# A change to a kernel

A Trainium2 kernel in Tile. Each change is traced through the code before it is run; then its result is given, and at the end why.

## The inputs

From the reference program:

~~~python
D_MODEL = 1024
BATCH = 1
SEQ = 1024
DEPTH = 1
DEC_BATCH = 8
DEC_SEQ = 8
PAST_LEN = 8192
PAGE_SIZE = 128
D_MIX = D_MODEL
POOL_WIDTH = D_MIX // 2
POOL_WINDOWS = (2, 4, 8, 16)
POOL_GROUPS = len(POOL_WINDOWS)
POOL_GROUP_DIM = POOL_WIDTH // POOL_GROUPS
POOL_BUF = max(POOL_WINDOWS) - 1
GLA_WIDTH = D_MIX - POOL_WIDTH
GLA_HEADS = 4
GLA_DV = GLA_WIDTH // GLA_HEADS
GLA_DK = GLA_DV // 2
GLA_KEY_WIDTH = GLA_HEADS * GLA_DK
GLA_RANK = 16
GLA_TAU = 16.0
GLA_CHUNK = 64
LN_EPS = 1e-5
RMS_EPS = 1e-6
DEEPNORM_ALPHA = (2.0 * DEPTH) ** 0.25
DEEPNORM_BETA = (8.0 * DEPTH) ** -0.25
SPLITS = (POOL_WIDTH, POOL_WIDTH, GLA_KEY_WIDTH, GLA_KEY_WIDTH, GLA_WIDTH, GLA_WIDTH, GLA_RANK)
D_IN = sum(SPLITS)
SPLIT_IDX = [int(i) for i in np.cumsum(SPLITS)[:-1]]
kernel_name = "hybrid_pool_gla_deepnorm_step"
_first_inputs = setup_inputs
_narrow_inputs = setup_inputs
~~~

The reference program's inputs, by name, type and shape:

~~~text
x_prompt: float32 [1, 1024, 1024]
x_sample: float32 [8, 8, 1024]
state_pool: float32 [1, 8, 15, 512]
state_gla: float32 [1, 8, 4, 64, 128]
w_in: float32 [1, 1024, 2576]
w_pool_map: float32 [1, 4, 128, 128]
pool_scale: float32 [1, 512]
w_gla_a2: float32 [1, 16, 256]
b_gla_a: float32 [1, 256]
gla_norm_g: float32 [1, 512]
w_out: float32 [1, 1024, 1024]
ln_g: float32 [1, 1024]
ln_b: float32 [1, 1024]
~~~

## The kernel

This version passes the check below.

~~~python
from contextlib import ExitStack
import concourse.bass as bass
import concourse.tile as tile
from concourse import mybir
from concourse._compat import with_exitstack
F32 = mybir.dt.float32
FR = mybir.dt.float32r
I32 = mybir.dt.int32
ALU = mybir.AluOpType
AF = mybir.ActivationFunctionType
AX = mybir.AxisListType
PSUM = bass.MemoryType.PSUM
D = 1024
NP = 1024
NS = 64
NT = NP + NS
CH = [(0, 384), (384, 384), (768, 320)]
NB = 8
HIST = 15
SEG = 8
ALPHA = 2.0 ** 0.25
LN_EPS = 1e-5
RMS_EPS = 1e-6
TAU = 16.0
LIMIT = 60.0
EXT2 = HIST + 256 + NB * (HIST + SEG)
EXP_LN = "natural_log_exp_and_others"
def chunk_of(tok):
    for i, (o, n) in enumerate(CH):
        if o <= tok < o + n:
            return i, tok - o
    raise ValueError(tok)
class Body:
    def __init__(self, tc, io, flag, safe):
        self.tc, self.nc, self.io, self.flag, self.safe = tc, tc.nc, io, flag, safe
        self.u = "s" if safe else "f"
        self.side = []
    def pool(self, name, bufs=1, side="left", space=None):
        kw = {"space": space} if space is not None else {"side": side}
        cm = self.tc.tile_pool(name=f"{name}{self.u}", bufs=bufs, **kw)
        p = cm.__enter__()
        self.cms[name] = cm
        return p
    def close(self, name):
        self.cms.pop(name).__exit__(None, None, None)
    def split(self, hi, lo, raw):
        self.nc.scalar.activation(hi.bitcast(FR), raw, AF.Copy)
        self.nc.vector.tensor_tensor(lo.bitcast(FR), raw, hi, op=ALU.subtract)
    def mm3(self, ps, ahi, alo, bhi, blo, first, last):
        nc = self.nc
        nc.tensor.matmul(ps, ahi.bitcast(FR), bhi.bitcast(FR), start=first, stop=False)
        nc.tensor.matmul(ps, ahi.bitcast(FR), blo.bitcast(FR), start=False, stop=False)
        nc.tensor.matmul(ps, alo.bitcast(FR), bhi.bitcast(FR), start=False, stop=last)
    def run_side(self, n=1):
        for _ in range(n):
            if not self.side:
                return
            self.side.pop(0)()
    def emit(self):
        self.cms = {}
        tc, nc, io, safe = self.tc, self.nc, self.io, self.safe
        const = self.pool("const")
        hlp = self.pool("hl", 3)
        rawp = self.pool("raw", 2)
        vmp = self.pool("vm", 10)
        xp = self.pool("xc", 1, "right")
        psp = self.pool("psp", 2, space=PSUM)
        psg = self.pool("psg", 6, space=PSUM)
        self.psp, self.psg, self.vmp, self.hlp, self.xp = psp, psg, vmp, hlp, xp
        ident = const.tile([128, 128], F32, name="ident")
        mask = const.tile([128, 128], F32, name="mask")
        smask = const.tile([NS, NS], F32, name="smask")
        bmask = const.tile([NS, NB], F32, name="bmask")
        wmap = const.tile([128, 2, 4, 128], F32, name="wmap")
        hist = const.tile([128, 4, NB, HIST], F32, name="hist")
        corr = const.tile([128, 4, 16], F32, name="corr")
        vecs = const.tile([128, 10], F32, name="vecs")
        wa2 = const.tile([16, 256], F32, name="wa2")
        eps = const.tile([128, 2], F32, name="eps")
        dec = const.tile([128, 2, 16], F32, name="dec")
        npool = const.tile([128, 4, 9, HIST], F32, name="npool")
        self.ident, self.mask, self.smask, self.bmask, self.dec = ident, mask, smask, bmask, dec
        self.eps, self.wmap, self.hist, self.corr, self.npool = eps, wmap, hist, corr, npool
        self.scale, self.norm, self.bias = vecs[:, 0:4], vecs[:, 4:8], vecs[:, 8:10]
        self.ones = const.tile([128, 128], F32, name="ones")
        ones = self.ones
        if safe:
            self.B = self.pool("bs").tile([128, 2, NT], F32, name="Bs")
        ep = self.pool("ep", 1)
        et = self.pool("et", 2)
        wmr = ep.tile([128, 4, 128], F32, name="wmr")
        onesf = ep.tile([128, 128], F32, name="onesf")
        wvp = self.pool("wv", 1, "right")
        xt = [xp.tile([128, 2, 8, CH[i][1]], F32, tag=f"xc{i}", name=f"xc{i}") for i in range(3)]
        wv = [wvp.tile([128, 2, 8, 264], F32, name=f"wv{i}") for i in range(2)]
        raws = {}
        def load_piece(what, i, k0, step):
            n = 264 if what == "v" else CH[i][1]
            if what == "v":
                t = rawp.tile([128, 4, n], F32, tag="raw", name="raw")
            else:
                t = hlp.tile([128, 4, n], F32, tag="hl", name="hl")
            for k in range(0, 4, step):
                src = io["wv"][i, :, k0 + k:k0 + k + step] if what == "v" else io[f"xt{i}"][:, k0 + k:k0 + k + step]
                nc.sync.dma_start(t[:, k:k + step], src)
            raws[what, i, k0] = t
        def split_piece(what, i, k0, step):
            t = raws.pop((what, i, k0))
            dst = wv[i] if what == "v" else xt[i]
            for k in range(0, 4, step):
                self.split(dst[:, 0, k0 + k:k0 + k + step], dst[:, 1, k0 + k:k0 + k + step], t[:, k:k + step])
        load_piece("v", 0, 0, 2)
        load_piece("x", 0, 0, 2)
        load_piece("v", 0, 4, 2)
        load_piece("x", 0, 4, 2)
        load_piece("x", 1, 0, 4)
        for t, nm in ((vecs, "vecs"), (wa2, "w_a2"), (ident, "ident"), (mask, "mask"), (smask, "smask"),
                      (bmask, "bmask"), (onesf, "ones"), (wmr, "w_map"), (hist, "hist"), (corr, "corr")):
            nc.gpsimd.dma_start(t, io[nm])
        rst = ep.tile([128, 384], F32, name="rst")
        rst2 = ep.tile([128, 320], F32, name="rst2")
        nc.gpsimd.dma_start(rst, io["rst"])
        nc.gpsimd.dma_start(rst2, io["rst2"])
        nc.gpsimd.memset(eps[:, 0:1], RMS_EPS)
        nc.gpsimd.memset(eps[:, 1:2], LN_EPS)
        nc.scalar.preload_act_table_set(EXP_LN)
        order = [("k", 0), ("k", 1), ("q", 0), ("q", 1)]
        order += [("u", g) for g in range(4)] + [("gp", g) for g in range(4)] + [("gg", g) for g in range(4)]
        base = {"u": 0, "gp": 4, "q": 8, "k": 10, "gg": 12}
        wt = {}
        def load_w(i):
            if i < 16:
                t = rawp.tile([128, 8, 128], F32, tag="raw", name="raw")
                nc.sync.dma_start(t, io["wm"][base[order[i][0]] + order[i][1]])
            else:
                t = rawp.tile([128, 1024], F32, tag="raw", name="raw")
                nc.sync.dma_start(t, io["w_out"][i - 16])
            raws["w", i] = t
        def split_w(i):
            t = hlp.tile([128, 2, 8, 128] if i < 16 else [128, 2, 1024], F32, tag="hl", name="hl")
            self.split(t[:, 0], t[:, 1], raws.pop(("w", i)))
            wt[i] = t
        self.v = {}
        fat = {}
        EQ = EK = None
        if not safe:
            EQ = ep.tile([128, 2, NT], F32, name="EQ")
            EK = ep.tile([128, 2, NT], F32, name="EK")
        tiles = [(0, 0, 128), (0, 128, 128), (0, 256, 128), (1, 0, 128), (1, 128, 128), (1, 256, 128),
                 (2, 0, 128), (2, 128, 128), (2, 256, 64)]
        def v_group(t, half):
            c, o, n = tiles[t]
            ps = psp.tile([128, 512], F32, tag="p", name="psv")
            for k in range(8):
                self.mm3(ps[:n, :264], xt[c][:, 0, k, o:o + n], xt[c][:, 1, k, o:o + n],
                         wv[half][:, 0, k], wv[half][:, 1, k], k == 0, k == 7)
            if half == 0:
                self.v[t] = vmp.tile([128, 4, 128], F32, tag="vm", name="vm")
                fat[t] = et.tile([128, 16], F32, tag="fa", bufs=4, name="fa")
            nc.scalar.activation(self.v[t][:n, 2 * half:2 * half + 2], ps[:n, :256], AF.Copy)
            nc.vector.tensor_copy(fat[t][:n, 8 * half:8 * half + 8], ps[:n, 256:264])
        def g_steps(c):
            o, n = CH[c]
            st = {}
            def s1():
                ps = psg.tile([16, 512], F32, tag="g", name="psfa")
                for t in range(3 * c, 3 * c + 3):
                    _, to, tn = tiles[t]
                    nc.tensor.transpose(ps[:, to:to + tn], fat[t][:tn], ident[:tn, :tn])
                st["fa"] = et.tile([16, 384], F32, tag="faT", name="faT")
                nc.vector.tensor_copy(st["fa"][:, :n], ps[:, :n])
            def s2(p):
                ps = psg.tile([128, 512], F32, tag="g", name="psgl")
                nc.tensor.matmul(ps[:, :n], wa2[:, p * 128:(p + 1) * 128], st["fa"][:, :n], start=True, stop=True)
                ab = et.tile([128, 384], F32, tag="ab", name="ab")
                mn = et.tile([128, 384], F32, tag="mn", name="mn")
                bb = et.tile([128, 384], F32, tag="bb", name="bb")
                b = self.bias[:, p:p + 1]
                nc.scalar.activation(ab[:, :n], ps[:, :n], AF.Abs, bias=b)
                nc.vector.tensor_scalar(mn[:, :n], ps[:, :n], b, 0.0, op0=ALU.add, op1=ALU.min)
                nc.scalar.activation(ab[:, :n], ab[:, :n], AF.Exp, scale=-1.0)
                nc.scalar.activation(ab[:, :n], ab[:, :n], AF.Ln, bias=1.0)
                nc.vector.tensor_tensor(mn[:, :n], mn[:, :n], ab[:, :n], op=ALU.subtract)
                dst = self.B[:, p, o:o + n] if safe else bb[:, :n]
                nc.vector.tensor_tensor_scan(dst, (rst if c < 2 else rst2)[:, :n], mn[:, :n], 0.0,
                                             op0=ALU.mult, op1=ALU.add)
                if not safe:
                    nc.vector.tensor_scalar(dst, dst, -LIMIT * TAU, None, op0=ALU.max)
                    nc.scalar.activation(EQ[:, p, o:o + n], dst, AF.Exp, scale=1.0 / TAU)
                    nc.scalar.activation(EK[:, p, o:o + n], dst, AF.Exp, scale=-1.0 / TAU)
            def s3():
                for i in range(3):
                    if c < 2:
                        e = o + 128 * i + 127
                        if safe:
                            nc.scalar.activation(dec[:, :, 3 * c + i], self.B[:, :, e], AF.Exp, scale=1.0 / TAU)
                        else:
                            nc.vector.tensor_copy(dec[:, :, 3 * c + i], EQ[:, :, e])
                src = self.B if safe else EQ
                if c == 2:
                    parts = [(dec[:, :, 6:8], src[:, :, 895:1024:128]), (dec[:, :, 8:16], src[:, :, 1031:NT:8])]
                    for d, s in parts:
                        if safe:
                            nc.scalar.activation(d, s, AF.Exp, scale=1.0 / TAU)
                        else:
                            nc.vector.tensor_copy(d, s)
            return [s1, lambda: s2(0), lambda: s2(1), s3]
        split_piece("v", 0, 0, 2)
        split_piece("x", 0, 0, 2)
        load_piece("v", 1, 0, 4)
        load_piece("x", 1, 4, 4)
        split_piece("v", 0, 4, 2)
        split_piece("x", 0, 4, 2)
        load_piece("v", 1, 4, 4)
        load_piece("x", 2, 0, 4)
        later = {
            (0, 0, 0): [("s", "v", 1, 0), ("s", "x", 1, 0)],
            (0, 0, 1): [("l", "x", 2, 4), ("s", "v", 1, 4)],
            (0, 1, 0): [("s", "x", 1, 4), ("w", 0)],
            (0, 1, 1): [("s", "x", 2, 0), ("w", 1)],
            (1, 0, 0): [("s", "x", 2, 4)],
            (2, 1, 0): [("sw", 0), ("w", 2)],
        }
        for c in range(3):
            for half in range(2):
                for i, t in enumerate(range(3 * c, 3 * c + 3)):
                    v_group(t, half)
                    for op in later.get((c, half, i), ()):
                        if op[0] == "s":
                            split_piece(*op[1:], 4)
                        elif op[0] == "l":
                            load_piece(*op[1:], 4)
                        elif op[0] == "w":
                            load_w(op[1])
                        else:
                            split_w(op[1])
                    if i != 0:
                        self.run_side()
            self.side += g_steps(c)
        self.close("wv")
        if not safe:
            self.side.append(self.emit_flag)
        kq = self.pool("kq", 1, "right")
        self.K = kq.tile([128, 2, NT], F32, name="K")
        self.Q = kq.tile([128, 2, NT], F32, name="Q")
        self.poolst = {}
        def group(i, c):
            kind, m = order[i]
            o, n = CH[c]
            ps = psp.tile([128, 512], F32, tag="p", name="psm")
            for k in range(8):
                self.mm3(ps[:, :n], wt[i][:, 0, k], wt[i][:, 1, k], xt[c][:, 0, k], xt[c][:, 1, k], k == 0, k == 7)
            src = ps[:, :n]
            if kind == "k":
                if safe:
                    nc.vector.tensor_copy(self.K[:, m, o:o + n], src)
                else:
                    nc.vector.tensor_tensor(self.K[:, m, o:o + n], src, EK[:, m, o:o + n], op=ALU.mult)
            elif kind == "q":
                if safe:
                    nc.vector.tensor_scalar(self.Q[:, m, o:o + n], src, 0.125, None, op0=ALU.mult)
                else:
                    nc.vector.scalar_tensor_tensor(self.Q[:, m, o:o + n], src, 0.125, EQ[:, m, o:o + n],
                                                   op0=ALU.mult, op1=ALU.mult)
            elif kind == "u":
                self.side += self.pool_steps(m, c, src)
            elif kind == "gp":
                sg = self.sgp.tile([128, 384], F32, tag="sg", name="sg")
                nc.scalar.activation(sg[:, :n], src, AF.Silu)
                pm = self.pmix[:, m, o:o + n]
                nc.vector.tensor_tensor(pm, pm, sg[:, :n], op=ALU.mult)
            else:
                sg = self.sgp.tile([128, 384], F32, tag="sg", name="sg")
                nc.scalar.activation(sg[:, :n], src, AF.Silu)
                for t in range(3 * c, 3 * c + 3):
                    _, to, tn = tiles[t]
                    pg = self.v[t][:, m, :tn]
                    nc.vector.scalar_tensor_tensor(pg, sg[:, to:to + tn], self.norm[:, m:m + 1], pg,
                                                   op0=ALU.mult, op1=ALU.mult)
        def unit(i, per_group):
            for c in range(3):
                group(i, c)
                if c == 0:
                    split_w(i + 1)
                    load_w(i + 3)
                self.run_side(per_group)
        for i in range(4):
            unit(i, 2)
        self.run_side(99)
        self.split(wmap[:, 0], wmap[:, 1], wmr)
        nc.scalar.activation(ones.bitcast(FR), onesf, AF.Copy)
        self.close("et")
        self.close("ep")
        pmp = self.pool("pm", 1)
        self.sgp = self.pool("sg", 1 if safe else 2)
        self.pmix = pmp.tile([128, 4, NT], F32, name="pmix")
        self.glp = self.pool("gl", 1)
        self.ptp = self.pool("pt", 2, "right")
        self.S = None
        slots = {}
        for c in range(9):
            steps = self.gla_steps(c)
            at = [2 * c, 2 * c + 1, 2 * c + 3] if c < 8 else [16, 17, 18, 19, 20]
            for w, step in zip(at, steps):
                slots.setdefault(w, []).insert(0, step)
        for i in range(4, 16):
            if i == 14:
                assert not slots
                self.run_side(99)
                nc.gpsimd.dma_start(io["o_npool"], npool)
                for name in ["gl", "pt", "kq"]:
                    self.close(name)
                lnp = self.pool("ln", 1)
                lng = lnp.tile([128, 2, D], F32, name="lng")
                nc.gpsimd.dma_start(lng[:, 0], io["ln_g"].partition_broadcast(128))
                nc.gpsimd.dma_start(lng[:, 1], io["ln_b"].partition_broadcast(128))
            for c in range(3):
                gi = (i - 4) * 3 + c
                group(i, c)
                if c == 0:
                    split_w(i + 1)
                    load_w(i + 3)
                if c == 1 and i == 15:
                    split_w(17)
                for step in slots.pop(gi, ()):
                    step()
                self.run_side(2)
        split_w(18)
        wo_a = xp.tile([128, 3, 2, 1024], F32, tag="xc0", name="wo_a")
        wo_b = xp.tile([128, 2, 2, 1024], F32, tag="xc1", name="wo_b")
        wo = {k: wt[16 + k] for k in range(3)}
        wraw = {}
        for k in range(3, 8):
            wo[k] = wo_a[:, k - 3] if k < 6 else wo_b[:, k - 6]
            wraw[k] = (lnp.tile([128, D], F32, tag="hh", bufs=3, name="wr") if k < 6
                       else rawp.tile([128, D], F32, tag="raw", name="wr"))
            nc.sync.dma_start(wraw[k], io["w_out"][k])
        mixt = {}
        xres = {}
        def load_res(t):
            n = tiles[t][2]
            xres[t] = lnp.tile([128, D], F32, tag="xr", bufs=2, name="xr")
            nc.sync.dma_start(xres[t][:n], io["x"][t * 128:t * 128 + n])
        def split_mix(t):
            n = tiles[t][2]
            m = lnp.tile([128, 8, 2, n], F32, tag="mx", bufs=2, name="mx")
            for h, src in ((0, self.pmix[:, :, t * 128:t * 128 + n]), (1, self.v[t][:, :, :n])):
                hi, lo = m[:, 4 * h:4 * h + 4, 0], m[:, 4 * h:4 * h + 4, 1]
                nc.scalar.activation(hi.bitcast(FR), src, AF.Copy)
                nc.vector.tensor_tensor(lo.bitcast(FR), src, hi, op=ALU.subtract)
            mixt[t] = m
        def out_tile(t):
            n = tiles[t][2]
            m = mixt.pop(t)
            ps = [psp.tile([128, 512], F32, tag="p", name="pso0"), psg.tile([128, 512], F32, tag="g", name="pso1")]
            for k in range(8):
                for h in range(2):
                    w = wo[k][:, :, h * 512:(h + 1) * 512]
                    if n == 128:
                        self.mm3(ps[h], m[:, k, 0], m[:, k, 1], w[:, 0], w[:, 1], k == 0, k == 7)
                    else:
                        both = (ps[h], m[:, k].rearrange("p a t -> p (a t)").bitcast(FR), w[:, 0].bitcast(FR))
                        rest = (ps[h][:n], m[:, k, 0].bitcast(FR), w[:, 1].bitcast(FR))
                        if k == 0:
                            nc.tensor.matmul(*both, start=True, stop=False)
                            nc.tensor.matmul(*rest, start=False, stop=False)
                        else:
                            nc.tensor.matmul(*rest, start=False, stop=False)
                            nc.tensor.matmul(*both, start=False, stop=k == 7)
            hh = lnp.tile([128, D], F32, tag="hh", bufs=3, name="hh")
            x = xres.pop(t)
            st = lnp.tile([128, 2, 6], F32, tag="st", bufs=2, name="st")
            if n < 128:
                lo = lnp.tile([NS, D], F32, name="lores")
                for h in range(2):
                    nc.scalar.activation(lo[:, h * 512:(h + 1) * 512], ps[h][64:128], AF.Copy)
                nc.vector.scalar_tensor_tensor(x[:n], x[:n], ALPHA, lo, op0=ALU.mult, op1=ALU.add)
            for h in range(2):
                s = slice(h * 512, (h + 1) * 512)
                nc.vector.scalar_tensor_tensor(hh[:n, s], x[:n, s], ALPHA if n == 128 else 1.0, ps[h][:n],
                                               op0=ALU.mult, op1=ALU.add)
                nc.vector.bn_stats(st[:n, h], hh[:n, s])
            mv = lnp.tile([128, 4], F32, tag="mv", bufs=2, name="mv")
            nc.vector.bn_aggr(mv[:n, 0:2], st[:n])
            nc.scalar.activation(mv[:n, 2:3], mv[:n, 1:2], AF.Ln, bias=eps[:n, 1:2])
            nc.scalar.activation(mv[:n, 3:4], mv[:n, 2:3], AF.Exp, scale=-0.5)
            nc.vector.tensor_scalar(hh[:n], hh[:n], mv[:n, 0:1], mv[:n, 3:4], op0=ALU.subtract, op1=ALU.mult)
            eng = nc.gpsimd if t < 7 else nc.vector
            eng.tensor_tensor(hh[:n], hh[:n], lng[:n, 0], op=ALU.mult)
            eng.tensor_tensor(hh[:n], hh[:n], lng[:n, 1], op=ALU.add)
            nc.sync.dma_start(io["o_y"][t * 128:t * 128 + n], hh[:n])
        load_res(0)
        load_res(1)
        split_mix(0)
        for k in range(3, 8):
            self.split(wo[k][:, 0], wo[k][:, 1], wraw[k])
        nc.scalar.preload_act_table_set(EXP_LN)
        for t in range(9):
            if t + 1 < 9:
                split_mix(t + 1)
            out_tile(t)
            if t + 2 < 9:
                load_res(t + 2)
        for name in ["ln", "sg", "pm"]:
            self.close(name)
        if safe:
            self.close("bs")
        for name in ["vm", "raw", "hl", "const", "xc", "psg", "psp"]:
            self.close(name)
    def emit_flag(self):
        nc = self.nc
        mn = self.flag.tile([128, 1], F32, name="mn1")
        nc.vector.tensor_reduce(mn, self.dec, axis=AX.XY, op=ALU.min)
        ps = self.psg.tile([1, 512], F32, tag="g", name="psfl")
        nc.tensor.transpose(ps[:, :128], mn, self.ident)
        m2 = self.flag.tile([1, 2], F32, name="m2")
        nc.vector.tensor_reduce(m2[:, 0:1], ps[:, :128], axis=AX.X, op=ALU.min)
        nc.vector.tensor_scalar(m2[:, 1:2], m2[:, 0:1], FLAG_MIN, None, op0=ALU.is_lt)
        self.flag_i = self.flag.tile([1, 1], I32, name="flag_i")
        nc.vector.tensor_copy(self.flag_i, m2[:, 1:2])
    def pool_steps(self, g, c, src):
        nc, pt = self.nc, self.ptp
        o, n = CH[c]
        w = 2 ** (g + 1)
        width = HIST + n if c < 2 else EXT2
        ue = pt.tile([128, EXT2], F32, tag="ue", bufs=2, name="ue")
        np_ = n if c < 2 else 256
        prev = self.poolst.get(g)
        if prev is None:
            nc.gpsimd.memset(ue[:, :HIST], 0.0)
        else:
            nc.vector.tensor_copy(ue[:, :HIST], prev[:, 384:384 + HIST])
        self.poolst[g] = ue
        nc.scalar.activation(ue[:, HIST:HIST + np_], src[:, :np_], AF.Copy)
        segs = None
        if c == 2:
            segs = ue[:, HIST + 256:].rearrange("p (b s) -> p b s", b=NB)
            nc.scalar.activation(segs[:, :, HIST:], src[:, np_:].rearrange("p (b s) -> p b s", b=NB), AF.Copy)
            nc.gpsimd.tensor_copy(segs[:, :, :HIST], self.hist[:, g])
            nc.gpsimd.tensor_copy(self.npool[:, g, 0], ue[:, 256:256 + HIST])
            nc.gpsimd.tensor_copy(self.npool[:, g, 1:], segs[:, :, SEG:])
        cur = ue
        for s in range(g + 1):
            d = 2 ** s
            nxt = pt.tile([128, EXT2], F32, tag="ws", bufs=2, name="ws")
            lo = 2 * d - 1
            nc.vector.tensor_tensor(nxt[:, lo:width], cur[:, lo:width], cur[:, lo - d:width - d], op=ALU.add)
            cur = nxt
        if c == 0:
            nc.vector.tensor_tensor(cur[:, HIST:HIST + 16], cur[:, HIST:HIST + 16], self.corr[:, g], op=ALU.mult)
        hl = pt.tile([128, 2, 384], F32, tag="pdhl", bufs=1 if self.safe else 2, name="pdhl")
        pd = pt.tile([128, 384], F32, tag="pd", bufs=1, name="pd")
        nc.vector.scalar_tensor_tensor(pd[:, :np_], cur[:, HIST:HIST + np_], 1.0 / w, ue[:, HIST:HIST + np_],
                                       op0=ALU.mult, op1=ALU.subtract)
        if c == 2:
            cs = cur[:, HIST + 256:EXT2].rearrange("p (b s) -> p b s", b=NB)
            nc.vector.scalar_tensor_tensor(pd[:, np_:n].rearrange("p (b s) -> p b s", b=NB), cs[:, :, HIST:],
                                           1.0 / w, segs[:, :, HIST:], op0=ALU.mult, op1=ALU.subtract)
        self.split(hl[:, 0, :n], hl[:, 1, :n], pd[:, :n])
        def step():
            ps = self.psg.tile([128, 512], F32, tag="g", name="psmap")
            self.mm3(ps[:, :n], self.wmap[:, 0, g], self.wmap[:, 1, g], hl[:, 0, :n], hl[:, 1, :n], True, True)
            nc.scalar.activation(self.pmix[:, g, o:o + n], ps[:, :n], AF.Copy, scale=self.scale[:, g:g + 1])
        return [lambda: None, step]
    def gla_steps(self, c):
        nc, gl = self.nc, self.glp
        sample = c == 8
        t0, n = (128 * c, 128) if not sample else (NP, NS)
        K, Q = self.K[:, :, t0:t0 + n], self.Q[:, :, t0:t0 + n]
        msk = self.smask if sample else self.mask
        st = {}
        rows = [slice(0, 64), slice(64, 128)]
        def g_tile(name):
            return self.psg.tile([128, 512], F32, tag="g", name=name)
        def s1():
            Kst, Qi = K, Q
            am = gl.tile([128, 4, 128], F32, tag="am", bufs=1 if self.safe else 2, name="am")
            st["am"] = am
            if self.safe:
                Kst, Qi = self.safe_scores(c, am, t0, n, sample)
            st["Qi"] = Qi
            pk = g_tile("pskt")
            for p in range(2):
                nc.tensor.transpose(pk[:n, p * 128:(p + 1) * 128], Kst[:, p], self.ident)
            if not self.safe:
                pa = [g_tile("psa0"), g_tile("psa1")]
                for h in range(4):
                    r, p = rows[h % 2], h // 2
                    nc.tensor.matmul(pa[h % 2][:n, p * n:(p + 1) * n], K[r, p], Q[r, p], start=True, stop=True)
            kt = gl.tile([128, 256], F32, tag="kt", bufs=1 if self.safe else 2, name="kt")
            nc.scalar.activation(kt[:n], pk[:n, :256], AF.Copy)
            st["kt"] = kt
            if not self.safe:
                for e in range(2):
                    nc.vector.tensor_tensor(am[:n, e::2, :n], pa[e][:n, :2 * n].rearrange("s (p t) -> s p t", p=2),
                                            msk[:n, :n].unsqueeze(1).broadcast_to([n, 2, n]), op=ALU.mult)
            if sample:
                s0 = self.hlp.tile([128, 2, NB, 128], F32, tag="hl", name="s0")
                nc.sync.dma_start(s0, self.io["s0"])
                st["s0"] = s0
                qb = gl.tile([128, 2, NB, 2, SEG], F32, name="qb")
                nc.gpsimd.memset(qb, 0.0)
                for p in range(2):
                    for h in range(2):
                        nc.vector.tensor_copy(qb[rows[h], p, :, h, :],
                                              Qi[rows[h], p].rearrange("k (b s) -> k b s", b=NB))
                st["qb"] = qb
        def s2():
            v, am, kt = self.v[c], st["am"], st["kt"]
            if not sample:
                pp = g_tile("psp_")
                for h in range(4):
                    p = h // 2
                    nc.tensor.matmul(pp[rows[h % 2], p * 128:(p + 1) * 128], kt[:, h * 64:(h + 1) * 64], v[:, h],
                                     start=True, stop=True)
                po = [g_tile("pso0"), g_tile("pso1")]
                for h in range(4):
                    p, r = h // 2, rows[h % 2]
                    dst = po[h % 2][:, p * 128:(p + 1) * 128]
                    if c > 0:
                        nc.tensor.matmul(dst, self.S[r, p], st["Qi"][r, p], start=True, stop=False)
                    nc.tensor.matmul(dst, v[:, h], am[:, h], start=c == 0, stop=True)
                sn = self.S if self.safe and c > 0 else gl.tile([128, 2, 128], F32, tag="S", bufs=1 if self.safe else 2, name="S")
                ppv = pp[:, :256].rearrange("k (p v) -> k p v", p=2)
                db = self.dec[:, :, c:c + 1].broadcast_to([128, 2, 128])
                if c == 0:
                    if self.safe:
                        nc.vector.tensor_copy(sn, ppv)
                    else:
                        nc.vector.tensor_tensor(sn, ppv, db, op=ALU.mult)
                elif self.safe:
                    nc.vector.tensor_tensor(sn, self.S, db, op=ALU.mult)
                    nc.vector.tensor_tensor(sn, sn, ppv, op=ALU.add)
                else:
                    nc.vector.tensor_tensor(sn, ppv, self.S, op=ALU.add)
                    nc.vector.tensor_tensor(sn, sn, db, op=ALU.mult)
                self.S = sn
                if c == 7:
                    nc.gpsimd.dma_start(self.io["o_sp"], sn)
            else:
                po = g_tile("pso_")
                pov = po[:, :256].rearrange("v (p b h s) -> v p b h s", p=2, b=NB, h=2)
                for p in range(2):
                    for b in range(NB):
                        o = p * 128 + b * 16
                        nc.tensor.matmul(po[:, o:o + 16], st["s0"][:, p, b],
                                         st["qb"][:, p, b].rearrange("k h s -> k (h s)"),
                                         start=p == 0 and b == 0, stop=False)
                for h in range(4):
                    nc.tensor.matmul(pov[:, h // 2, :, h % 2], v[:n, h],
                                     am[:n, h, :n].rearrange("s (b t) -> s b t", b=NB), start=False, stop=h == 3)
            st["po"] = po
            nn = 4 * n
            hl = gl.tile([128, 2, 512], F32, tag="sqhl", bufs=1, name="sqhl")
            sq = gl.tile([128, 512], F32, tag="sq", bufs=1, name="sq")
            if sample:
                nc.scalar.activation(sq[:, :nn], po[:, :nn], AF.Square)
            else:
                for e in range(2):
                    nc.scalar.activation(sq[:, e * 256:(e + 1) * 256], po[e][:, :256], AF.Square)
            self.split(hl[:, 0, :nn], hl[:, 1, :nn], sq[:, :nn])
            st["hl"] = hl
        def s2b(q):
            v, kt, s0 = self.v[c], st["kt"], st["s0"]
            km = gl.tile([NS, 4, 256], F32, name="km")
            nc.vector.tensor_tensor(km, kt[:n].unsqueeze(1).broadcast_to([NS, 4, 256]),
                                    self.bmask[:, 4 * q:4 * q + 4].unsqueeze(2).broadcast_to([NS, 4, 256]),
                                    op=ALU.mult)
            for p in range(2):
                pp = g_tile("pss")
                for b in range(4):
                    for h in range(2):
                        nc.tensor.matmul(pp[rows[h], b * 128:(b + 1) * 128],
                                         km[:, b, (2 * p + h) * 64:(2 * p + h + 1) * 64], v[:n, 2 * p + h],
                                         start=True, stop=True)
                sv = s0[:, p, 4 * q:4 * q + 4]
                pv = pp.rearrange("k (b v) -> k b v", b=4)
                db = self.dec[:, p, 8 + 4 * q:12 + 4 * q].unsqueeze(2).broadcast_to([128, 4, 128])
                if self.safe:
                    nc.vector.tensor_tensor(sv, sv, db, op=ALU.mult)
                    nc.vector.tensor_tensor(sv, sv, pv, op=ALU.add)
                else:
                    nc.vector.tensor_tensor(sv, sv, pv, op=ALU.add)
                    nc.vector.tensor_tensor(sv, sv, db, op=ALU.mult)
            if q == 1:
                nc.gpsimd.dma_start(self.io["o_ss"], s0)
        def s3():
            nn = 4 * n
            hl, po = st["hl"], st["po"]
            pm = g_tile("psms")
            for i in range(2):
                nc.tensor.matmul(pm[:, :nn], self.ones.bitcast(FR), hl[:, i, :nn].bitcast(FR), start=i == 0, stop=i == 1)
            rs = gl.tile([128, 512], F32, tag="rs", bufs=1, name="rs")
            nc.scalar.preload_act_table_set(EXP_LN)
            nc.scalar.activation(rs[:, :nn], pm[:, :nn], AF.Ln, bias=self.eps[:, 0:1])
            nc.scalar.activation(rs[:, :nn], rs[:, :nn], AF.Exp, scale=-0.5)
            page = self.vmp.tile([128, 4, 128], F32, tag="vm", name="vm")
            if not sample:
                for e in range(2):
                    nc.vector.tensor_tensor(page[:, e::2], po[e][:, :256].rearrange("v (p t) -> v p t", p=2),
                                            rs[:, e * 256:(e + 1) * 256].rearrange("v (p t) -> v p t", p=2),
                                            op=ALU.mult)
            else:
                for h in range(4):
                    pov = po[:, :256].rearrange("v (p b h s) -> v p b h s", p=2, b=NB, h=2)
                    rsv = rs[:, :256].rearrange("v (p b h s) -> v p b h s", p=2, b=NB, h=2)
                    nc.vector.tensor_tensor(page[:, h, :n].rearrange("v (b s) -> v b s", b=NB),
                                            pov[:, h // 2, :, h % 2], rsv[:, h // 2, :, h % 2], op=ALU.mult)
            self.v[c] = page
        if sample:
            return [s1, s2, lambda: s2b(0), lambda: s2b(1), s3]
        return [s1, s2, s3]
    def safe_scores(self, c, am, t0, n, sample):
        nc, gl = self.nc, self.glp
        B = self.B[:, :, t0:t0 + n]
        K, Q = self.K[:, :, t0:t0 + n], self.Q[:, :, t0:t0 + n]
        seg = SEG if sample else n
        rows = [slice(0, 64), slice(64, 128)]
        shape = [128, 2, 128]
        def blk(ap, w):
            return ap.rearrange("k p (b s) -> k p b s", s=w)
        def t_(nm):
            return gl.tile(shape, F32, tag=nm, name=nm)[:, :, :n]
        ql, kl = t_("ql"), t_("kl")
        dd = ql
        tmp = gl.tile([128, 4, 128], F32, tag="rs", name="lt")
        lev, first, h = 0, True, seg // 2
        while True:
            if h >= 1:
                w = 2 * h
                r = blk(B, w)[:, :, :, h - 1:h]
                for p in range(2):
                    nc.vector.tensor_tensor(blk(dd, w)[:, p], blk(B, w)[:, p],
                                            r[:, p].broadcast_to([128, n // w, w]), op=ALU.subtract)
                nc.vector.tensor_scalar(kl, dd, 0.0, None, op0=ALU.max)
                nc.vector.tensor_scalar(ql, dd, 0.0, None, op0=ALU.min)
                nc.scalar.activation(ql, ql, AF.Exp, scale=1.0 / TAU)
                nc.vector.tensor_tensor(ql, ql, Q, op=ALU.mult)
                nc.scalar.activation(kl, kl, AF.Exp, scale=-1.0 / TAU)
                nc.vector.tensor_tensor(kl, kl, K, op=ALU.mult)
                q_, k_ = ql, kl
            else:
                q_, k_ = Q, K
            pa = [self.psg.tile([128, 512], F32, tag="g", name=f"psl{e}") for e in range(2)]
            for hd in range(4):
                rr, p = rows[hd % 2], hd // 2
                nc.tensor.matmul(pa[hd % 2][:n, p * n:(p + 1) * n], k_[rr, p], q_[rr, p], start=True, stop=True)
            ml = gl.tile([128, 128], F32, tag="lv", bufs=1, name="lv")
            nc.gpsimd.dma_start(ml, self.io["lvs" if sample else "lvp"][:, lev])
            mb = ml[:n, :n].unsqueeze(1).broadcast_to([n, 2, n])
            dst = am if first else tmp
            for e in range(2):
                nc.vector.tensor_tensor(dst[:n, e::2, :n], pa[e][:n, :2 * n].rearrange("s (p t) -> s p t", p=2), mb,
                                        op=ALU.mult)
            if not first:
                nc.vector.tensor_tensor(am[:n, :, :n], am[:n, :, :n], tmp[:n, :, :n], op=ALU.add)
            first = False
            lev += 1
            if h < 1:
                break
            h //= 2
        qi, ks = t_("ql"), t_("kl")
        nc.scalar.activation(qi, B, AF.Exp, scale=1.0 / TAU)
        nc.vector.tensor_tensor(qi, qi, Q, op=ALU.mult)
        for p in range(2):
            e = blk(B, seg)[:, p, :, seg - 1:seg].broadcast_to([128, n // seg, seg])
            nc.vector.tensor_tensor(blk(ks, seg)[:, p], e, blk(B, seg)[:, p], op=ALU.subtract)
        nc.scalar.activation(ks, ks, AF.Exp, scale=1.0 / TAU)
        nc.vector.tensor_tensor(ks, ks, K, op=ALU.mult)
        return ks, qi
FLAG_MIN = 1.3e-24
@with_exitstack
def layer_kernel(ctx: ExitStack, tc: tile.TileContext, io):
    nc = tc.nc
    flag = ctx.enter_context(tc.tile_pool(name="flag", bufs=1))
    fast = Body(tc, io, flag, False)
    with tc.manual_schedule():
        fast.emit()
    v = nc.values_load(fast.flag_i[0:1, 0:1], min_val=0, max_val=1)
    with tc.If(v == 1):
        Body(tc, io, flag, True).emit()
_OUTS = {"o_y": (NT, D), "o_npool": (128, 4, 9, HIST), "o_sp": (128, 2, 128), "o_ss": (128, 2, NB, 128)}
def _lay_out(x_prompt, x_sample, state_pool, state_gla, w_in, w_pool_map, pool_scale, w_gla_a2, b_gla_a,
             gla_norm_g, w_out, ln_g, ln_b):
    import numpy as np
    def arr(a):
        return np.asarray(a)
    x = np.concatenate([arr(x_prompt)[0], arr(x_sample).reshape(NS, D)], axis=0)
    ins = {"x": x}
    for i, (o, n) in enumerate(CH):
        ins[f"xt{i}"] = x[o:o + n].T.reshape(8, 128, n).transpose(1, 0, 2)
    w = arr(w_in)[0]
    cols = lambda a, b: w[:, a:b].reshape(8, 128, b - a).transpose(1, 0, 2)
    ins["wm"] = np.stack([cols(128 * m, 128 * (m + 1)) for m in range(12)]
                         + [cols(2048 + 128 * m, 2048 + 128 * (m + 1)) for m in range(4)])
    ins["wv"] = np.stack([np.concatenate([cols(1536 + 256 * i, 1792 + 256 * i), cols(2560 + 8 * i, 2568 + 8 * i)], axis=2)
                          for i in range(2)])
    ins["w_out"] = arr(w_out)[0].reshape(8, 128, D)
    ins["w_map"] = arr(w_pool_map)[0].transpose(1, 0, 2)
    ins["w_a2"] = arr(w_gla_a2)[0]
    ins["vecs"] = np.concatenate([arr(pool_scale)[0].reshape(4, 128).T, arr(gla_norm_g)[0].reshape(4, 128).T,
                                  arr(b_gla_a)[0].reshape(2, 128).T], axis=1)
    ins["ln_g"] = arr(ln_g)[0]
    ins["ln_b"] = arr(ln_b)[0]
    ins["hist"] = arr(state_pool)[0].reshape(NB, HIST, 4, 128).transpose(3, 2, 0, 1)
    ins["s0"] = arr(state_gla)[0].reshape(NB, 2, 2, 64, 128).transpose(2, 3, 1, 0, 4).reshape(128, 2, NB, 128)
    ids = np.arange(128)
    ins["ident"] = np.eye(128)
    ins["ones"] = np.full((128, 128), 1.0 / 128)
    ins["mask"] = ids[:, None] <= ids[None, :]
    sid = np.arange(NS)
    same = sid[:, None] // SEG == sid[None, :] // SEG
    ins["smask"] = (sid[:, None] <= sid[None, :]) & same
    ins["bmask"] = sid[:, None] // SEG == np.arange(NB)[None, :]
    corr = np.ones((4, 16))
    for g in range(4):
        for j in range(16):
            corr[g, j] = 2 ** (g + 1) / min(j + 1, 2 ** (g + 1))
    ins["corr"] = np.broadcast_to(corr, (128, 4, 16))
    rst = np.arange(384) % 128 != 0
    rst2 = np.concatenate([np.arange(256) % 128 != 0, np.arange(NS) % SEG != 0])
    ins["rst"] = np.broadcast_to(rst, (128, 384))
    ins["rst2"] = np.broadcast_to(rst2, (128, 320))
    for nm, seg, size in (("lvp", 128, 128), ("lvs", SEG, NS)):
        m = np.zeros((128, 8, 128))
        i = np.arange(size)
        lev, h = 0, seg // 2
        while h >= 1:
            b = i // (2 * h)
            up = i % (2 * h) >= h
            m[:size, lev, :size] = (b[:, None] == b[None, :]) & ~up[:, None] & up[None, :]
            lev, h = lev + 1, h // 2
        m[:size, lev, :size] = np.eye(size)
        ins[nm] = m
    return {k: np.ascontiguousarray(a, dtype=np.float32) for k, a in ins.items()}
def _build(nc, ins):
    io = {k: nc.dram_tensor(k + "_dram", a.shape, F32, kind="ExternalInput").ap() for k, a in ins.items()}
    for k, s in _OUTS.items():
        io[k] = nc.dram_tensor(k + "_dram", s, F32, kind="ExternalOutput").ap()
    with tile.TileContext(nc) as tc:
        layer_kernel(tc, io)
    return {k + "_dram": a for k, a in ins.items()}
def _collect(res):
    import numpy as np
    y = res["o_y_dram"]
    npool = res["o_npool_dram"].transpose(2, 3, 1, 0).reshape(9, HIST, 512)
    sp = res["o_sp_dram"].reshape(2, 64, 2, 128).transpose(2, 0, 1, 3).reshape(1, 1, 4, 64, 128)
    ss = res["o_ss_dram"].reshape(2, 64, 2, NB, 128).transpose(3, 2, 0, 1, 4).reshape(1, NB, 4, 64, 128)
    out = (y[:NP].reshape(1, NP, D), y[NP:].reshape(NB, SEG, D), npool[:1].reshape(1, 1, HIST, 512), sp,
           npool[1:].reshape(1, NB, HIST, 512), ss)
    return tuple(np.ascontiguousarray(a) for a in out)
def kernel(**inputs):
    import concourse.bacc as bacc
    from concourse.bass_utils import run_bass_kernel_spmd
    nc = bacc.Bacc("TRN2", target_bir_lowering=False, num_devices=1)
    arrays = _build(nc, _lay_out(**inputs))
    r = run_bass_kernel_spmd(nc, [arrays], core_ids=[0])
    return _collect(r.results[0])
~~~

## The check

Each version is built for the chip and then run in the instruction-level simulator with its race detector on. The run must end, and the outputs must be finite and agree with the reference within bounds. A version can fail by a data race, a semaphore race, a deadlock, NaN or inf, wrong values, a read of memory that it has not written, or a refusal by the build. The simulator fills memory that was never written with NaN and refuses most reads of bytes that still belong to an earlier tile. Tile gives a tile its slot at its first write; tiles of one tag take their slots in the order in which the code first writes them, while other ready work may be reordered; a deadlock over slots is found when the kernel is built.

## Change 1, to the kernel above

~~~diff
--- before.py
+++ after.py
@@ -34,7 +34,7 @@
     def __init__(self, tc, io, flag, safe):
         self.tc, self.nc, self.io, self.flag, self.safe = tc, tc.nc, io, flag, safe
         self.u = "s" if safe else "f"
-        self.side = []
+        self.slot, self.due = 0, []
     def pool(self, name, bufs=1, side="left", space=None):
         kw = {"space": space} if space is not None else {"side": side}
         cm = self.tc.tile_pool(name=f"{name}{self.u}", bufs=bufs, **kw)
@@ -51,11 +51,15 @@
         nc.tensor.matmul(ps, ahi.bitcast(FR), bhi.bitcast(FR), start=first, stop=False)
         nc.tensor.matmul(ps, ahi.bitcast(FR), blo.bitcast(FR), start=False, stop=False)
         nc.tensor.matmul(ps, alo.bitcast(FR), bhi.bitcast(FR), start=False, stop=last)
-    def run_side(self, n=1):
-        for _ in range(n):
-            if not self.side:
-                return
-            self.side.pop(0)()
+    def later(self, delay, fn):
+        self.due.append((self.slot + delay, fn))
+    def tick(self, upto=None):
+        lim = self.slot if upto is None else upto
+        run = [d for d in self.due if d[0] <= lim]
+        self.due = [d for d in self.due if d[0] > lim]
+        for _, fn in sorted(run, key=lambda d: d[0]):
+            fn()
+        self.slot += 1
     def emit(self):
         self.cms = {}
         tc, nc, io, safe = self.tc, self.nc, self.io, self.safe
@@ -234,17 +238,18 @@
                             load_w(op[1])
                         else:
                             split_w(op[1])
-                    if i != 0:
-                        self.run_side()
-            self.side += g_steps(c)
+                    self.tick()
+            for d, fn in zip((0, 2, 3, 4), g_steps(c)):
+                self.later(d, fn)
         self.close("wv")
         if not safe:
-            self.side.append(self.emit_flag)
+            self.later(6, self.emit_flag)
         kq = self.pool("kq", 1, "right")
         self.K = kq.tile([128, 2, NT], F32, name="K")
         self.Q = kq.tile([128, 2, NT], F32, name="Q")
         self.poolst = {}
         def group(i, c):
+            chain = None
             kind, m = order[i]
             o, n = CH[c]
             ps = psp.tile([128, 512], F32, tag="p", name="psm")
@@ -263,7 +268,7 @@
                     nc.vector.scalar_tensor_tensor(self.Q[:, m, o:o + n], src, 0.125, EQ[:, m, o:o + n],
                                                    op0=ALU.mult, op1=ALU.mult)
             elif kind == "u":
-                self.side += self.pool_steps(m, c, src)
+                chain = self.pool_steps(m, c, src)
             elif kind == "gp":
                 sg = self.sgp.tile([128, 384], F32, tag="sg", name="sg")
                 nc.scalar.activation(sg[:, :n], src, AF.Silu)
@@ -277,16 +282,17 @@
                     pg = self.v[t][:, m, :tn]
                     nc.vector.scalar_tensor_tensor(pg, sg[:, to:to + tn], self.norm[:, m:m + 1], pg,
                                                    op0=ALU.mult, op1=ALU.mult)
-        def unit(i, per_group):
+            self.tick()
+            if chain is not None:
+                chain()
+            if c == 0:
+                split_w(i + 1)
+                load_w(i + 3)
+            if c == 1 and i == 15:
+                split_w(17)
+        for i in range(4):
             for c in range(3):
                 group(i, c)
-                if c == 0:
-                    split_w(i + 1)
-                    load_w(i + 3)
-                self.run_side(per_group)
-        for i in range(4):
-            unit(i, 2)
-        self.run_side(99)
         self.split(wmap[:, 0], wmap[:, 1], wmr)
         nc.scalar.activation(ones.bitcast(FR), onesf, AF.Copy)
         self.close("et")
@@ -297,16 +303,14 @@
         self.glp = self.pool("gl", 1)
         self.ptp = self.pool("pt", 2, "right")
         self.S = None
-        slots = {}
         for c in range(9):
             steps = self.gla_steps(c)
             at = [2 * c, 2 * c + 1, 2 * c + 3] if c < 8 else [16, 17, 18, 19, 20]
             for w, step in zip(at, steps):
-                slots.setdefault(w, []).insert(0, step)
+                self.later(w, step)
         for i in range(4, 16):
             if i == 14:
-                assert not slots
-                self.run_side(99)
+                assert not self.due
                 nc.gpsimd.dma_start(io["o_npool"], npool)
                 for name in ["gl", "pt", "kq"]:
                     self.close(name)
@@ -315,16 +319,7 @@
                 nc.gpsimd.dma_start(lng[:, 0], io["ln_g"].partition_broadcast(128))
                 nc.gpsimd.dma_start(lng[:, 1], io["ln_b"].partition_broadcast(128))
             for c in range(3):
-                gi = (i - 4) * 3 + c
                 group(i, c)
-                if c == 0:
-                    split_w(i + 1)
-                    load_w(i + 3)
-                if c == 1 and i == 15:
-                    split_w(17)
-                for step in slots.pop(gi, ()):
-                    step()
-                self.run_side(2)
         split_w(18)
         wo_a = xp.tile([128, 3, 2, 1024], F32, tag="xc0", name="wo_a")
         wo_b = xp.tile([128, 2, 2, 1024], F32, tag="xc1", name="wo_b")
@@ -439,29 +434,31 @@
             nc.gpsimd.tensor_copy(segs[:, :, :HIST], self.hist[:, g])
             nc.gpsimd.tensor_copy(self.npool[:, g, 0], ue[:, 256:256 + HIST])
             nc.gpsimd.tensor_copy(self.npool[:, g, 1:], segs[:, :, SEG:])
-        cur = ue
-        for s in range(g + 1):
-            d = 2 ** s
-            nxt = pt.tile([128, EXT2], F32, tag="ws", bufs=2, name="ws")
-            lo = 2 * d - 1
-            nc.vector.tensor_tensor(nxt[:, lo:width], cur[:, lo:width], cur[:, lo - d:width - d], op=ALU.add)
-            cur = nxt
-        if c == 0:
-            nc.vector.tensor_tensor(cur[:, HIST:HIST + 16], cur[:, HIST:HIST + 16], self.corr[:, g], op=ALU.mult)
-        hl = pt.tile([128, 2, 384], F32, tag="pdhl", bufs=1 if self.safe else 2, name="pdhl")
-        pd = pt.tile([128, 384], F32, tag="pd", bufs=1, name="pd")
-        nc.vector.scalar_tensor_tensor(pd[:, :np_], cur[:, HIST:HIST + np_], 1.0 / w, ue[:, HIST:HIST + np_],
-                                       op0=ALU.mult, op1=ALU.subtract)
-        if c == 2:
-            cs = cur[:, HIST + 256:EXT2].rearrange("p (b s) -> p b s", b=NB)
-            nc.vector.scalar_tensor_tensor(pd[:, np_:n].rearrange("p (b s) -> p b s", b=NB), cs[:, :, HIST:],
-                                           1.0 / w, segs[:, :, HIST:], op0=ALU.mult, op1=ALU.subtract)
-        self.split(hl[:, 0, :n], hl[:, 1, :n], pd[:, :n])
-        def step():
-            ps = self.psg.tile([128, 512], F32, tag="g", name="psmap")
-            self.mm3(ps[:, :n], self.wmap[:, 0, g], self.wmap[:, 1, g], hl[:, 0, :n], hl[:, 1, :n], True, True)
-            nc.scalar.activation(self.pmix[:, g, o:o + n], ps[:, :n], AF.Copy, scale=self.scale[:, g:g + 1])
-        return [lambda: None, step]
+        def chain():
+            cur = ue
+            for s in range(g + 1):
+                d = 2 ** s
+                nxt = pt.tile([128, EXT2], F32, tag="ws", bufs=2, name="ws")
+                lo = 2 * d - 1
+                nc.vector.tensor_tensor(nxt[:, lo:width], cur[:, lo:width], cur[:, lo - d:width - d], op=ALU.add)
+                cur = nxt
+            if c == 0:
+                nc.vector.tensor_tensor(cur[:, HIST:HIST + 16], cur[:, HIST:HIST + 16], self.corr[:, g], op=ALU.mult)
+            hl = pt.tile([128, 2, 384], F32, tag="pdhl", bufs=1 if self.safe else 2, name="pdhl")
+            pd = pt.tile([128, 384], F32, tag="pd", bufs=1, name="pd")
+            nc.vector.scalar_tensor_tensor(pd[:, :np_], cur[:, HIST:HIST + np_], 1.0 / w, ue[:, HIST:HIST + np_],
+                                           op0=ALU.mult, op1=ALU.subtract)
+            if c == 2:
+                cs = cur[:, HIST + 256:EXT2].rearrange("p (b s) -> p b s", b=NB)
+                nc.vector.scalar_tensor_tensor(pd[:, np_:n].rearrange("p (b s) -> p b s", b=NB), cs[:, :, HIST:],
+                                               1.0 / w, segs[:, :, HIST:], op0=ALU.mult, op1=ALU.subtract)
+            self.split(hl[:, 0, :n], hl[:, 1, :n], pd[:, :n])
+            def step():
+                ps = self.psg.tile([128, 512], F32, tag="g", name="psmap")
+                self.mm3(ps[:, :n], self.wmap[:, 0, g], self.wmap[:, 1, g], hl[:, 0, :n], hl[:, 1, :n], True, True)
+                nc.scalar.activation(self.pmix[:, g, o:o + n], ps[:, :n], AF.Copy, scale=self.scale[:, g:g + 1])
+            self.later(1, step)
+        return chain
     def gla_steps(self, c):
         nc, gl = self.nc, self.glp
         sample = c == 8
~~~

### Trace

1. The diff, hunk by hunk, in its order.
 - `__init__`: the list `self.side` is replaced by a counter `self.slot = 0` and a list `self.due`.
 - `run_side` is replaced by `later(delay, fn)`, which stores `(slot + delay, fn)`, and `tick()`, which runs entries due at or before the current slot and then increments the slot.
 - v loop: each of the 18 `v_group` calls is now followed by a tick. `g_steps(c)` is registered with delays 0, 2, 3, 4 (tiles `fa`, `faT`, `ab`, `mn`, `bb`, `EQ`, `EK`, `dec`, PSUM tag `g`).
 - `emit_flag` gets delay 6.
 - `group`: a tick is added after the evacuation. Then come the pool chain, `split_w`, `load_w`, and `split_w(17)`.
 - `unit` and `run_side(99)` go away; the k/q loop calls `group` directly.
 - GLA steps are registered with `later(w, step)`. The dictionary `slots` disappears, and the assert becomes `assert not self.due`.
 - `pool_steps`: the shift-add chain becomes a closure `chain`, and the map step is registered with delay 1.

2. Are the new names sound? Inside `emit` there is a local dictionary `later = {...}`, used as `later.get((c, half, i), ())`. The method is always called as `self.later`, so the two do not collide. `group` sets `chain = None` at its head and only the `u` branch rebinds it. The closure `chain` uses `ue`, `segs`, `np_`, `width`, `w` and `src`-independent values, all bound earlier in `pool_steps`. These names are settled.

3. v loop, first trips. For c = 0 the six ticks take the slot from 0 to 6, with nothing due. `g_steps(0)` is then due at 6, 8, 9, 10. In c = 1, the tick after `v_group(3, 0)` runs at slot 6 and executes s1, which reads `fat[0..2]`. By then `fat[3]` has been allocated, and the tag `fa` has `bufs=4`, so four tiles fit. s2(0) runs at slot 8, s2(1) at 9, s3 at 10. All of chunk 0 of `EK` and `EQ` is written before slot 11.

4. v loop, middle and last. After c = 1 the slot is 12; `g_steps(1)` is due at 12, 14, 15, 16 and runs inside the c = 2 ticks, slots 12 to 17. Chunk 1 of `EK` is thus written by slot 15. After c = 2 the slot is 18, and `g_steps(2)` is due at 18 (s1), 20 (s2(0)), 21 (s2(1)), 22 (s3). `emit_flag` is due at 24, after s3 at 22 has filled `dec[:, :, 6:16]`, so the flag's reduction over `dec` comes after its writes.

5. Does every k/q group find its `EK` or `EQ` chunk written? The loop is `for i in range(4): for c in range(3): group(i, c)`, and `order[0]` is `("k", 0)`. Within `group`, the evacuation `nc.vector.tensor_tensor(self.K[:, m, o:o + n], src, EK[:, m, o:o + n], op=ALU.mult)` stands before `self.tick()`.
 - group(0, 0): slot 18. Reads `EK[:, 0, 0:384]`, written at slot 8. The tick then runs s1 of chunk 2; slot becomes 19.
 - group(0, 1): slot 19. Reads `EK[:, 0, 384:768]`, written at slot 14. The tick has nothing due; slot becomes 20.
 - group(0, 2): slot 20. Reads `EK[:, 0, 768:1088]`. Its writer is `nc.scalar.activation(EK[:, p, o:o + n], dst, AF.Exp, scale=-1.0 / TAU)` in s2(0) of chunk 2, due at 20. It is executed by the tick that follows this read, so the read is emitted first.

6. Could the earlier program have had the same order? It ran two side steps per group: after group(0, 0) came s1 and s2(0), after group(0, 1) came s2(1) and s3. The chunk 2 exponentials therefore preceded group(0, 2). The new delay of 2 places s2(0) one group later, which is the difference.

7. Could anything else supply or order those bytes? `EK` is allocated once from `ep` as `[128, 2, NT]`, and its only writer is s2. Columns 768 to 1087 of p = 0 have no earlier write. The tile as a whole already has its slot, from chunk 0's write, so the read has an address and no wait for a first write is needed. Dependencies are derived from code order, so the later exponential is seen as a write after this read, and it is held behind the read rather than ahead of it. Nothing was released on the left stack under `ep` in the fast body before this point (`wv` is on the right), so these bytes have not been used by another tile and hold the simulator's NaN fill.

8. Are the other k/q reads also early? group(1, 2) is at slot 23 and reads `EK[:, 1, 768:1088]`, written at 21. The q groups begin at slot 24, after every chunk of `EQ`. The defect is confined to 320 columns of `K[:, 0]`, which hold chunks 6, 7 and the sample tokens for heads 0 and 1.

9. Remaining places: the GLA order. The slot is 30 when the steps are registered, so due values are 30 to 50. Formerly `insert(0, step)` ran s2 of chunk c+1 ahead of s3 of chunk c in slot 2c+3; the stable sort now runs s3(c) first. That reads `sqhl`, which has `bufs=1`, before s2(c+1) rewrites it, an easier order for that single buffer. s3(c) also reads `po` of chunk c before s2(c+1) takes three more `g` banks. The last step at slot 50 precedes i = 14 at slot 60, so `assert not self.due` holds.

10. Remaining places: the pool chain. `chain` runs after the tick, so the map step registered at slot 31 with delay 1 is due at 32. By then at most two `pdhl` tiles are live: step 0 runs in the tick of slot 32, and only afterwards does the third chain write a new `pdhl`, with `bufs=2` in the fast body. The last u group is at slot 41, its map step is due at 43, and it shares that tick with later `gp` groups. `gp` for chunk 0 of m = 0 reads `pmix` at slot 42, long after slot 32; m = 3, c = 2 reads it at slot 53. No early read turns up here.

11. Weighing. The schedule, slot counters, name handling, GLA order and pool chain trace through. The read of `EK[:, 0, 768:1088]` in group(0, 2) precedes its only writer in code order, on every schedule and for every input. It multiplies never-written memory into `K`. The forecast is a read of memory that was never written; if the tool only reports the poison fill, the same fault would appear as NaN in `K` and then in the scores. No earlier build refusal or slot cycle was found.

Verdict before the run: it reads memory that it has not written, or goes out of bounds (chance of passing: 3 in 100).

### Result

The version read memory that it had not written, or went out of bounds.

~~~text
RuntimeError: Attempt to read data for sbuf tensor EK_142 (id: 34) accessed memory that's uninitialized
~~~

## Trying a fix

Step 5 found it: tile `EK_142` (id 34) is `EK`, read in group(0, 2) before s2(0)'s tick. The delays must put s2(0) at 19. Separately, `later(1, step)` lets the next chain precede its reader of single-buffered safe `pdhl`; delay 0 restores that order.

~~~diff
--- before.py
+++ after.py
@@ -240,5 +240,5 @@
                             split_w(op[1])
                     self.tick()
-            for d, fn in zip((0, 2, 3, 4), g_steps(c)):
+            for d, fn in zip((0, 1, 2, 3), g_steps(c)):
                 self.later(d, fn)
         self.close("wv")
@@ -458,5 +458,5 @@
                 self.mm3(ps[:, :n], self.wmap[:, 0, g], self.wmap[:, 1, g], hl[:, 0, :n], hl[:, 1, :n], True, True)
                 nc.scalar.activation(self.pmix[:, g, o:o + n], ps[:, :n], AF.Copy, scale=self.scale[:, g:g + 1])
-            self.later(1, step)
+            self.later(0, step)
         return chain
     def gla_steps(self, c):
~~~

Chunk 2's s2(0) now runs in slot 19's tick, before group(0, 2) reads `EK`; s2(1) and s3 follow at 20 and 21, before the flag at 24. Each map step runs in the next group's tick, before the next chain writes `pdhl`, so one buffer suffices. `self.due` still empties after slot 50. The remaining risk is a fault in the GLA interleaving that the first fault hid; the counted orders make that unlikely. Chance of passing: 88 in 100.

The patched version passed the check.

The run confirms that the `EK` fault is gone; the patched version was not run on a chip. The edit to `(0, 1, 2, 3)` cures it and gives up one group of delay for `s2(0)`, `s2(1)` and `s3`. The text of the try says that the delays must put `s2(0)` at 19; that is the latest slot that serves, and slot 18, after `s1`, would also come before the read. The edit to `self.later(0, step)` adds order beyond that fault and gives up the map step's extra group of delay. Its need for the safe `pdhl` is not proven.

## Why change 1 failed

The deciding rule comes from the check: bytes must be written before they are read. Before the change, `run_side(2)` after `group(0, 0)` emitted `s1` and `s2(0)`, so the exponentials stood in the code ahead of the multiply. By the code, a chip (not run) would multiply whatever SBUF held into 320 columns of `K[:, 0]`, so harm is expected there too.

The trace in hindsight. The forecast was right, and step 5 decided it.

Step 6 is false in "places s2(0) one group later". The earlier program emitted it after the evacuation of `group(0, 0)` and the changed one after that of `group(0, 2)`, which is two groups later. The conclusion does not depend on that count.

The result settles the doubt in step 11 between a refused read and a NaN: the read itself was refused. Step 10 counted `pdhl` for the fast body, with `bufs=2`, and left out the safe body, where `bufs=1`. The failing run does not show whether that matters, and the patched version changed the place together with the delays. No step rested on left-out lines.

To carry over. When a step queue is replaced by delays counted in slots, compute the slot of each deferred writer and of each direct reader, and check whether the reader runs before or after the tick of its own slot, above all for the last chunk.
